# A change to a kernel

A Trainium2 kernel in raw Bass for eight cores. Each change is traced through the code before it is run; then its result is given, and at the end why.

## The inputs

From the reference program:

~~~python
D_MODEL = 1024
BATCH = 2
SEQ = 8192
DEPTH = 2
N_MIXERS = 2
CONV_WIDTH = 31
POOL_WINDOWS = (2, 4, 8, 16)
N_POOL_GROUPS = len(POOL_WINDOWS)
POOL_GROUP_DIM = D_MODEL // N_POOL_GROUPS
D_FF = ((8 * D_MODEL // 3 + 255) // 256) * 256
N_ADA = 6
EPS = 1e-6
N_CONV_LAYERS = (DEPTH + 1) // 2
N_POOL_LAYERS = DEPTH // 2
def setup_inputs(seed: int = 0) -> dict:
    key = jax.random.key(seed)
    ks = iter(jax.random.split(key, 32))
    D, F = D_MODEL, D_FF
    nrm = lambda shape, s: jax.random.normal(next(ks), shape, jnp.float32) * s
    return {
        "x": nrm((BATCH, SEQ, D), 1.0),
        "c": nrm((BATCH, D), 1.0),
        "ada_w": nrm((DEPTH, D, N_ADA * D), 0.5 * D ** -0.5),
        "ada_b": nrm((DEPTH, N_ADA * D), 0.01),
        "norm_mix_g": 1.0 + nrm((DEPTH, D), 0.02),
        "norm_ffn_g": 1.0 + nrm((DEPTH, D), 0.02),
        "conv_w1": nrm((N_CONV_LAYERS, D, 2 * D), D ** -0.5),
        "conv_b1": nrm((N_CONV_LAYERS, 2 * D), 0.01),
        "conv_wdw": nrm((N_CONV_LAYERS, CONV_WIDTH, D), CONV_WIDTH ** -0.5),
        "conv_bdw": nrm((N_CONV_LAYERS, D), 0.01),
        "conv_ln_g": 1.0 + nrm((N_CONV_LAYERS, D), 0.02),
        "conv_ln_b": nrm((N_CONV_LAYERS, D), 0.01),
        "conv_w2": nrm((N_CONV_LAYERS, D, D), D ** -0.5),
        "conv_b2": nrm((N_CONV_LAYERS, D), 0.01),
        "pool_w": nrm((N_POOL_LAYERS, N_POOL_GROUPS, POOL_GROUP_DIM, POOL_GROUP_DIM), POOL_GROUP_DIM ** -0.5),
        "pool_ls": 1.0 + nrm((N_POOL_LAYERS, D), 0.02),
        "ffn_w_gate": nrm((DEPTH, D, F), D ** -0.5),
        "ffn_w_up": nrm((DEPTH, D, F), D ** -0.5),
        "ffn_w_down": nrm((DEPTH, F, D), F ** -0.5),
        "final_g": 1.0 + nrm((D,), 0.02),
    }
~~~

## The kernel

This version passes the check below. Parts that the changes do not touch are left out, as marked.

~~~python
import numpy as np
import contextlib
import concourse.bass as bass
import concourse.mybir as mybir
from concourse.bass_utils import run_bass_kernel_spmd
F32 = mybir.dt.float32
BF16 = mybir.dt.bfloat16
U8 = mybir.dt.uint8
AF = mybir.ActivationFunctionType
ALU = mybir.AluOpType
DSIZE = {F32: 4, BF16: 2, U8: 1}
D = 1024
NCH = 8
FF = 2816
NFC = 22
KW = 31
TOK = 2048
PH = 8
HB = 6
NB = HB + TOK // PH
NT = NB * PH
TB0 = [0, 54, 106, 158, 210]
TNB = [54, 52, 52, 52, 52]
NTL = len(TB0)
TILES = list(range(NTL))
SKIP = {"a1": 0, "a3": 4, "f0": 4, "pm": 4, "f1": 6, "fin": 6}
NG = 8
NM = 5
TAP = NG * NM
PIECES = [(0, 4), (4, 4), (8, 4), (12, 4), (16, 3), (19, 3)]
NP = len(PIECES)
NF = 4
NMAX = PH * max(TNB)
EPS = 1e-6
ADA_BLK = 512
N_ADA_BLK = 6 * D // ADA_BLK
POOL_W = (2, 4, 8, 16)
QB = [12, 13, 13, 13, 13]
BANDC = PH * (13 + 3 * 12 + 3 * 2)
PV = {}
# ... lines 41 to 45 left out
NPV = _o
class Ev:
    def __init__(self, sem, keys, step=1):
        self.sem = sem
        self.at = {k: step * (i + 1) for i, k in enumerate(keys)}
def blocks(k, j):
    lo = SKIP[k] if j == 0 else 0
    return TB0[j] + lo, TNB[j] - lo
def ncols(k, j):
    return PH * blocks(k, j)[1]
def spread(groups, steps):
    out, s = [], 0
    for g in range(groups):
        k = -(-(steps - s) // (groups - g))
        out.append(list(range(s, s + k)))
        s += k
    return out
PE_LEN = {"mods": 5, "bw": 5, "st": 8, "pw1": 16, "conv": 3, "pw2": 8, "g": 8, "u": 8, "dn": 4, "q": 3, "mix": 5}
CHAIN_LEN = {"st": 0, "rt": 32, "rc": 8, "sc": 5, "ln": 7, "q": 9, "mix": 8, "sq": 3, "xb": 3, "y": 4, "mods": 6}
def weave(base, *tracks):
    out = []
    for n, (t, lo, hi) in enumerate([(base, 0, 1)] + list(tracks)):
        w = [(PE_LEN if n == 0 else CHAIN_LEN).get(s[0], 0) for s in t]
        total, at = max(1, sum(w)), 0
        for s, v in zip(t, w):
            out.append((lo + (hi - lo) * (at + (v / 2 if n == 0 else 0)) / total, n, s))
            at += v
    return [s for _, _, s in sorted(out, key=lambda v: v[:2])]
def sq(k, j):
    return [("sq", k, j, c) for c in range(NCH)]
def norm(k, j):
    return [("st", k, j), ("rt", k, j), ("rc", k, j)] + [("sc", k, j, c) for c in range(NCH)]
def lnorm(j):
    return [("st", "a3", j), ("rt", "a3", j), ("rc", "a3", j)] + [("ln", j, c) for c in range(NCH)]
def with_squares(steps, k, j):
    out = []
    for c, s in enumerate(steps):
        out += [s] + ([("sq", k, j, c - 1)] if c else [])
    return out + [("sq", k, j, NCH - 1)]
def ffn_unit(unit, before, k=None):
    dn = [("dn",) + before + (do,) for do in range(NCH)] if before else []
    dn = with_squares(dn, k, before[2]) if k else dn
    if not unit:
        return dn
    out = []
    for fi, share in enumerate(spread(PIECES[unit[1]][1], len(dn))):
        out += [("g",) + unit + (fi,), ("u",) + unit + (fi,)] + [dn[i] for i in share]
    return out
def first_order():
    out = sq("a1", 0) + [("st", "a1", 0), ("rt", "a1", 0), ("rc", "a1", 0), ("mods", 2), ("mods", 3), ("der", 0, "mix")]
    out += [("sc", "a1", 0, c) for c in range(NCH)]
    for j in TILES:
        steps = [("pw1", oc, j) for oc in range(4)]
        for oc in range(4 if j == 0 else 0):
            steps.insert(2 * oc + 1, ("mask", oc))
        if j == 0:
            nxt = sq("a1", 1) + norm("a1", 1)
            steps = [("mods", 0), ("mods", 1), ("der", 0, "sh"), ("bw", 0)] + steps[:4] + [("bw", 1)] + steps[4:]
            out += steps[:8] + nxt[:9] + steps[8:11] + nxt[9:11] + steps[11:] + nxt[11:]
        elif j + 1 < NTL:
            nxt = sq("a1", j + 1) + norm("a1", j + 1)
            out += nxt[:8] + steps[:1] + nxt[8:11] + steps[1:2] + nxt[11:14] + steps[2:3] + nxt[14:17] + steps[3:] + nxt[17:]
        else:
            out += steps
    base = [(oc, j) for oc in range(4, NCH) for j in TILES]
    after = {i: [] for i in range(len(base))}
    for c, at in enumerate(((1, 2), (3, 4), (5, 6), (8, 9), (10, 11), (13, 14), (18, 19))):
        for g in range(NG):
            after[at[g // 4]].append(("conv", c, g))
    for c, at in ((2, 3), (3, 5), (4, 7), (5, 10), (6, 12), (7, 15)):
        for q in range(4):
            after[at + q // 2].append(("cm", c, q))
    for i in range(4, 9):
        after[1 + 4 * (i - 4)] += [("mods", i), ("ada", i + 1)]
    after[5].append(("der", 0, "gm"))
    for i, t in enumerate([("xb", j, c) for j in TILES for c in range(NCH)]):
        after[8 + i // 4].append(t)
    out += [("cm", c, q) for c in range(2) for q in range(4)]
    for i, (oc, j) in enumerate(base):
        out += [("bw", oc // 2)] if j == 0 and oc % 2 == 0 else []
        out += [("pw1", oc, j)] + ([("mask", oc)] if j == 0 else []) + after[i]
    return out + [("conv", NCH - 1, g) for g in range(NG)]
def order():
# ... lines 129 to 151 left out
    before = units[-1]
# ... lines 153 to 168 left out
        steps = ffn_unit(unit, before, k)
# ... lines 170 to 184 left out
        before = unit
# ... lines 186 to 201 left out
def build_nc():
    nc = bass.Bass("TRN2", target_bir_lowering=False)
    x_d = nc.dram_tensor("x", [128, NCH, NT], F32, kind="ExternalInput").ap()
    pv_d = nc.dram_tensor("pv", [128, NPV], F32, kind="ExternalInput").ap()
    adaw_d = nc.dram_tensor("adaw", [2, N_ADA_BLK, 128, NCH * ADA_BLK], F32, kind="ExternalInput").ap()
    w1_d = nc.dram_tensor("w1", [4, 128, NCH * 512], F32, kind="ExternalInput").ap()
    wv_d = nc.dram_tensor("wv", [128, NCH * TAP * PH], F32, kind="ExternalInput").ap()
    w2_d = nc.dram_tensor("w2", [128, NCH * D], F32, kind="ExternalInput").ap()
    wg_d = nc.dram_tensor("wg", [2, 128, NCH * FF], F32, kind="ExternalInput").ap()
    wu_d = nc.dram_tensor("wu", [2, 128, NCH * FF], F32, kind="ExternalInput").ap()
    wd_d = nc.dram_tensor("wd", [2, 128, NFC * D], F32, kind="ExternalInput").ap()
    pw_d = nc.dram_tensor("pw", [128, 4 * 2 * 256], F32, kind="ExternalInput").ap()
    band_d = nc.dram_tensor("band", [128, 4 * BANDC], F32, kind="ExternalInput").ap()
    y_d = nc.dram_tensor("y", [128, NCH, TOK], F32, kind="ExternalOutput").ap()
    with contextlib.ExitStack() as st:
        SB_BYTES = 212480
        sb = st.enter_context(nc.sbuf_tensor("sb", [128, SB_BYTES], U8))
        ps = st.enter_context(nc.psum_tensor("ps", [128, 4096], F32))
        cur = [0]
        def carve(nbytes):
            a = cur[0]
            cur[0] = a + (nbytes + 63) // 64 * 64
            assert cur[0] <= SB_BYTES, ("SBUF overflow", cur[0])
            return a
        def view(off, shape, dt):
            n = int(np.prod(shape)) * DSIZE[dt]
            a = sb[:, off:off + n].bitcast(dt)
            if len(shape) == 2:
                a = a.rearrange("p (a b) -> p a b", a=shape[0])
            elif len(shape) == 3:
                a = a.rearrange("p (a b c) -> p a b c", a=shape[0], b=shape[1])
            return a
        def cols(buf, n):
            return buf[:, :n].rearrange("p (s b) -> p s b", s=PH)
        X = view(carve(NCH * NT * 4), [NCH, NT], F32)
        UV_off = carve(NCH * NT * 2)
        UV = view(UV_off, [NCH, PH, NB], BF16)
        PVS = view(carve(NPV * 4), [NPV], F32)
        MOD = view(carve(2 * 48 * 4), [2, 48], F32)
        DER = view(carve(2 * 6 * 8 * 4), [2, 6, 8], F32)
        CACT = view(carve(8 * 2), [8], BF16)
        CSIL = view(carve(8 * 4), [8], F32)
        SHB = view(carve(8 * 2), [8], BF16)
        B1E = view(carve(16 * 4), [16], F32)
        EQ = view(carve(16 * 2), [16], BF16)
        ONESD = view(carve(128 * 2), [128], BF16)
        EPSB = view(carve(4), [1], F32)
        RS = [view(carve(NMAX * 4), [NMAX], F32) for _ in range(2)]
        TB = [view(carve(NMAX * 4), [NMAX], F32) for _ in range(2)]
        SG = [view(carve(NMAX * 4), [NMAX], F32) for _ in range(2)]
        SLOT = 3 * NCH * NF * 128 * 2
        SQ_BYTES = NCH * 416 * 2
        HA_off = carve(NCH * NT * 2)
        HA = view(HA_off, [NCH, NT], BF16)
        SQF = view(HA_off + SLOT, [NCH, 416], BF16)
        MEAN = view(HA_off + SLOT + SQ_BYTES, [416], F32)
# ... lines 258 to 261 left out
        SQA = view(R_off + NCH * D * 2, [NCH, 416], BF16)
        CM_off = R_off + NCH * D * 2
        CM = [view(CM_off + i * TAP * 256, [TAP, 16, PH], BF16) for i in range(2)]
        UP_off = CM_off + 2 * TAP * 256
        UP = [view(UP_off + i * NG * NB * 2, [NG, NB], BF16) for i in range(3)]
# ... lines 267 to 275 left out
        PW = view(P_off, [4, 2, 256], BF16)
        BAND = view(P_off + 4096, [4, BANDC], BF16)
        Q = [view(P_off + 4096 + 3520 + i * D * 2, [D], BF16) for i in range(5)]
        SQP = view(P_off + 4096 + 3520 + 5 * D * 2, [NCH, 416], BF16)
        assert 4 * BANDC * 2 <= 3520 and 4096 + 3520 + 5 * D * 2 + SQ_BYTES <= SLOT
        ADA_off = carve(NCH * ADA_BLK * 2)
        ADA = view(ADA_off, [NCH, ADA_BLK], BF16)
        ADA4 = [view(o, [NCH, ADA_BLK], BF16) for o in (UV_off + 4 * NT * 2, ADA_off, HA_off, HA_off + NCH * ADA_BLK * 2)]
        HM = view(ADA_off, [NCH, 416], BF16)
        Z_off = carve(2 * NF * 416 * 2)
        Z = [view(Z_off + i * NF * 416 * 2, [NF, 416], BF16) for i in range(2)]
        WV = view(Z_off, [NCH * TAP, PH], BF16)
        PSB = [ps[:, b * 512:(b + 1) * 512] for b in range(8)]
        def pv(name, i=0, n=1):
            return PVS[:, PV[name] + i: PV[name] + i + n]
        def mod_vec(L, v):
            return MOD[:, L, v * 8:(v + 1) * 8]
        def xv(k, j, c):
            t = X[:, c, PH * TB0[j]:PH * (TB0[j] + TNB[j])].rearrange("p (s b) -> p s b", s=PH)
            return t[:, :, TNB[j] - blocks(k, j)[1]:]
        def uv(k, j, c):
            b0, nb = blocks(k, j)
            return UV[:, c, :, b0:b0 + nb]
        ALL = order()
        def of(*kinds):
            return [s for s in ALL if s[0] in kinds]
        PAIR = of("pw1", "g")
        PAIR_I = {s: i for i, s in enumerate(PAIR)}
        OUT = of("conv", "pw2", "dn", "mix")
        OUT_I = {s: i for i, s in enumerate(OUT)}
        ONE = [s for s in ALL if s[0] in ("mods", "bw") or s[:2] == ("st", "a3") or s[0] == "q" and s[3] == 0]
        ONE_I = {s: i for i, s in enumerate(ONE)}
        ZERO = [s for s in ALL if s[0] == "st" or s[0] == "q" and s[3] == 1]
        ZERO_I = {s: i for i, s in enumerate(ZERO)}
        TBS = [s for s in of("sc", "ln") if s[1] != "a1"]
        TBS_I = {s: i for i, s in enumerate(TBS)}
        STS = of("st")
        UNITS = []
# ... lines 314 to 316 left out
        UNIT_I = {u: i for i, u in enumerate(UNITS)}
        RING = [(L, p) for L in (0, 1) for p in range(NP)]
        def sem(name):
            return st.enter_context(nc.semaphore(name))
        d_pv = sem("d_pv")
        d_x = [sem("d_x%d" % j) for j in TILES]
        d_ada4 = [sem("d_ada4_%d" % i) for i in range(4)]
        d_ada = sem("d_ada")
        d_wv = sem("d_wv")
        d_w1 = [sem("d_w1_%d" % i) for i in range(4)]
# ... lines 327 to 349 left out
        dve_const = Ev(sem("dve_const"), range(4))
# ... lines 351 to 364 left out
        def slot_of(L, p):
            return RING.index((L, p)) % 3
        def ring_need(L, p):
            return 16 * (RING.index((L, p)) // 3 + 1)
        def sq_buf(k):
            return {"a1": SQ1, "a3": SQA, "pm": SQP}.get(k, SQF)
        def rs_buf(k):
            return RS[1] if k in ("a3", "pm") else RS[0]
        def last_use(k, j):
            return {"a3": ("ln", j, NCH - 1), "fin": ("y", j, NCH - 1)}.get(k, ("sc", k, j, NCH - 1))
        def b1_col(oc, gate):
            return B1E[:, 4 * (oc // 2) + 2 * gate + oc % 2:][:, :1]
        def pair_banks(s):
            i = PAIR_I[("g",) + s[1:] if s[0] == "u" else s] % 2
            return PSB[2 + 2 * i], PSB[3 + 2 * i]
        def out_bank(s):
            return PSB[6 + OUT_I[s] % 2]
        def part(j, i):
            if i < 0:
                return 0, PH * 2, Q[0]
            return (PH * 2 if j == 0 else 0) + i * PH * QB[j], PH * QB[j], Q[(1 + 4 * j + i) % 5]
        def band_own(j, i, g, lo=0):
            rows = PH * QB[j]
            o = 0 if j else PH * 13 + PH * 12 * (0 if i else 1 + lo)
            return BAND[:rows, g, o:o + rows]
        def band_past(j, i, g):
            o = PH * (13 + 3 * 12) + 16 * (2 if (j, i) == (0, 0) else 1 if j == 0 or (j, i) == (1, 0) else 0)
            return BAND[:part(*past(j, i))[1], g, o:o + 16]
        def past(j, i):
            return (j, i - 1) if i or j == 0 else (j - 1, 3)
        with nc.Block() as block:
            @block.sync
            def _(e):
                def up_load(c):
                    e.wait_ge(dve_u.sem, dve_u.at["pw1", c, NTL - 1])
                    e.wait_ge(dve_mask.sem, dve_mask.at["mask", c])
                    if c == 0:
                        e.wait_ge(pe_stat.sem, pe_stat.at["st", "a1", NTL - 1])
                    if c >= 3:
                        e.wait_ge(d_v[c % 3], 16 * NG * (c // 3))
                    for g in range(NG):
                        e.dma_start(out=UP[c % 3][:, g, :],
                                    in_=UV[16 * g:16 * (g + 1), c].rearrange("p s b -> p (s b)")).then_inc(d_up[c % 3], 16)
                def v_store(c):
                    for g in range(NG):
                        e.wait_ge(act_v.sem, act_v.at["conv", c, g])
                        if g == 0:
                            e.wait_ge(d_up[c % 3], 16 * NG * (c // 3 + 1))
                        e.dma_start(out=UV[16 * g:16 * (g + 1), c, :, 4:NB], in_=UP[c % 3][:, g, 4:NB]).then_inc(d_v[c % 3], 16)
                e.dma_start(out=PVS, in_=pv_d).then_inc(d_pv, 16)
                for j in TILES:
                    if j == 1:
                        e.wait_ge(d_ada4[1], 16)
                    if j in (2, 3):
                        e.wait_ge(d_w1[j - 2], 16)
                    a, b = PH * TB0[j], PH * (TB0[j] + TNB[j])
                    e.dma_start(out=X[:, :, a:b], in_=x_d[:, :, a:b]).then_inc(d_x[j], 16)
                up_load(0)
                for c in range(1, NCH):
                    up_load(c)
                    v_store(c - 1)
                v_store(NCH - 1)
                for j in TILES:
                    b0, nb = blocks("fin", j)
                    a = PH * (b0 - HB)
                    if j in (0, NTL - 1):
                        for c in range(NCH):
# ... lines 432 to 439 left out
            def _(e):
                def ada(i):
                    L, b = divmod(i, N_ADA_BLK)
                    src = adaw_d[L, b].rearrange("p (k c) -> p k c", k=NCH)
                    if i < 4:
                        e.dma_start(out=ADA4[i], in_=src).then_inc(d_ada4[i], 16)
                        return
                    if i == 4:
                        e.wait_ge(pe_mod.sem, pe_mod.at["mods", 1])
                    else:
                        e.wait_ge(pe_mod.sem, pe_mod.at["mods", i - 1])
                    e.dma_start(out=ADA, in_=src).then_inc(d_ada, 16)
                def w1(b):
                    if b == 3:
                        e.wait_ge(pe_pw1.sem, pe_pw1.at["pw1", 3, NTL - 1])
                    e.dma_start(out=W1[b], in_=w1_d[b].rearrange("p (k c) -> p k c", k=NCH)).then_inc(d_w1[b], 16)
                def w2(h):
                    e.wait_ge(pe_pw1.sem, pe_pw1.at["pw1", 7 if h else 1, NTL - 1])
                    if h == 1:
                        e.wait_ge(d_v[(NCH - 1) % 3], 16 * NG * ((NCH - 1) // 3 + 1))
                    a = NCH // 2
                    e.dma_start(out=W2[:, a * h:a * (h + 1), :],
                                in_=w2_d[:, a * h * D:a * (h + 1) * D].rearrange("p (k c) -> p k c", k=a)).then_inc(d_w2[h], 16)
                def weights(L, p):
# ... lines 464 to 467 left out
                    if r == 0:
                        e.wait_ge(pe_pw1.sem, pe_pw1.at["pw1", NCH - 1, NTL - 1])
                    elif r == 1:
                        for c in range(NCH - 3, NCH):
                            e.wait_ge(d_v[c % 3], 16 * NG * (c // 3 + 1))
                        e.wait_ge(pe_out.sem, pe_out.at["conv", NCH - 1, NG - 1])
                    elif r == 2:
                        e.wait_ge(pe_out.sem, pe_out.at["pw2", NTL - 1, NCH - 1])
                        e.wait_ge(pe_stat.sem, pe_stat.at["st", "a3", NTL - 1])
                    elif r == 7:
                        e.wait_ge(pe_out.sem, pe_out.at["mix", NTL - 1, NCH - 1])
                        e.wait_ge(pe_stat.sem, pe_stat.at["st", "pm", NTL - 1])
                    else:
                        e.wait_ge(pe_out.sem, pe_out.at[("dn",) + RING[r - 3] + (NTL - 1, NCH - 1)])
                    off = NCH * 128 * f0
                    e.dma_start(out=g[:, :, :nf * 128],
                                in_=wg_d[L, :, off:off + NCH * nf * 128].rearrange("p (k c) -> p k c", k=NCH)).then_inc(d_rg[0][s], 16)
                    e.dma_start(out=u[:, :, :nf * 128],
                                in_=wu_d[L, :, off:off + NCH * nf * 128].rearrange("p (k c) -> p k c", k=NCH)).then_inc(d_rg[1][s], 16)
                    e.dma_start(out=d[:, :nf, :],
                                in_=wd_d[L, :, f0 * D:(f0 + nf) * D].rearrange("p (f c) -> p f c", f=nf)).then_inc(d_rg[2][s], 16)
                ada(2)
                ada(3)
                e.wait_ge(d_x[0], 16)
                w1(0)
                ada(0)
                ada(1)
                e.wait_ge(d_x[1], 16)
                w1(1)
                e.wait_ge(d_x[NTL - 1], 16)
                e.dma_start(out=WV, in_=wv_d.rearrange("p (a r) -> p a r", r=PH)).then_inc(d_wv, 16)
                w1(2)
                ada(4)
                w1(3)
                w2(0)
                for s in ALL:
                    if s[0] == "ada":
                        ada(s[1])
                    elif s[0] == "w2":
                        w2(s[1])
# ... lines 508 to 514 left out
            def _(e):
                def out_free(s):
                    i = OUT_I[s]
                    if i >= 2:
                        t = OUT[i - 2]
                        if t[0] == "conv":
                            e.wait_ge(act_v.sem, act_v.at[t])
                        else:
                            e.wait_ge(dve_x.sem, dve_x.at[t])
                def pair_free(s):
                    i = PAIR_I[s]
                    if i >= 2:
                        t = PAIR[i - 2]
                        if t[0] == "pw1":
                            e.wait_ge(dve_u.sem, dve_u.at[t])
                        else:
                            e.wait_ge(dve_z.sem, dve_z.at[("u",) + t[1:]])
                def one_free(s):
                    i = ONE_I[s]
                    if i:
                        t = ONE[i - 1]
                        if t[0] == "mods":
                            e.wait_ge(dve_mod.sem, dve_mod.at[t])
                        elif t[0] == "bw":
                            e.wait_ge(dve_b1.sem, dve_b1.at[t])
                        elif t[0] == "q":
                            e.wait_ge(act_q.sem, act_q.at[t])
                        else:
                            e.wait_ge(dve_var.sem, dve_var.at[t[2], 1])
                def zero_free(s):
                    i = ZERO_I[s]
                    if i:
                        t = ZERO[i - 1]
                        if t[0] == "q":
                            e.wait_ge(act_q.sem, act_q.at[t])
                        elif t[1] == "a3":
                            e.wait_ge(act_mean.sem, act_mean.at[t[2]])
                        else:
                            e.wait_ge(act_rt.sem, act_rt.at[("rt",) + t[1:]])
                def mods(s):
                    i = s[1]
                    if i < 4:
                        e.wait_ge(d_ada4[i], 16)
                        w = ADA4[i]
                    else:
                        e.wait_ge(d_ada, 16 * (i - 3))
                        w = ADA
                    one_free(s)
                    for jj in range(4):
                        for kc in range(NCH):
                            m = e.matmul(PSB[1][:, jj:jj + 1], w[:, kc, jj * 128:(jj + 1) * 128],
                                         CACT[:, kc:kc + 1], start=kc == 0, stop=kc == NCH - 1)
                    m.then_inc(pe_mod.sem, 1)
                def shift_bias(s):
                    b = s[1]
                    e.wait_ge(d_w1[b], 16)
                    e.wait_ge(dve_der.sem, dve_der.at[0, "sh"])
                    one_free(s)
                    for jj in range(4):
                        for kc in range(NCH):
                            m = e.matmul(PSB[1][:, jj:jj + 1], W1[b][:, kc, jj * 128:(jj + 1) * 128], SHB[:, kc:kc + 1],
                                         start=kc == 0, stop=kc == NCH - 1)
                    m.then_inc(pe_bw.sem, 1)
                def stat(s):
                    _, k, j = s
                    n = ncols(k, j)
                    if (k, j) == ("a1", 0):
                        e.wait_ge(dve_const.sem, 4)
                    zero_free(s)
                    if k == "a3":
                        one_free(s)
                        for c in range(NCH):
                            e.wait_ge(act_sq.sem, act_sq.at["sq", k, j, c])
                            e.matmul(cols(PSB[0], n), ONESD, uv(k, j, c), start=c == 0, stop=c == NCH - 1)
                    bank = PSB[1] if k == "a3" else PSB[0]
                    for c in range(NCH):
                        e.wait_ge(act_sq.sem, act_sq.at["sq", k, j, c])
                        m = e.matmul(bank[:, :n], ONESD, sq_buf(k)[:, c, :n], start=c == 0, stop=c == NCH - 1)
                    m.then_inc(pe_stat.sem, 1)
                def pw1(s):
                    _, oc, j = s
                    n = ncols("a1", j)
                    a = PH * TB0[j]
                    w = W1[oc // 2]
                    jj = oc % 2
                    if j == 0:
                        e.wait_ge(d_w1[oc // 2], 16)
                    pair_free(s)
                    pa, pg = pair_banks(s)
                    for kc in range(NCH):
                        if oc == 0:
                            e.wait_ge(dve_h.sem, dve_h.at["sc", "a1", j, kc])
                        e.matmul(pa[:, :n], w[:, kc, jj * 128:(jj + 1) * 128], HA[:, kc, a:a + n],
                                 start=kc == 0, stop=kc == NCH - 1)
# ... lines 609 to 612 left out
                def conv(s):
                    _, c, g = s
                    if g == 0:
                        e.wait_ge(d_up[c % 3], 16 * NG * (c // 3 + 1))
                        e.wait_ge(dve_cm.sem, dve_cm.at["cm", c, 3])
                    out_free(s)
                    n = NB - 4
                    for m_ in range(NM):
                        m = e.matmul(out_bank(s)[:, :n], CM[c % 2][:, g * NM + m_].rearrange("p a r -> p (a r)"),
                                     UP[c % 3][:, g, 4 - m_:NB - m_], start=m_ == 0, stop=m_ == NM - 1)
                    m.then_inc(pe_out.sem, 1)
# ... lines 624 to 636 left out
                def gate(s):
                    _, L, p, j, fi = s
                    k = "f%d" % L
                    n = ncols(k, j)
                    pair_free(s)
                    if j == 0 and fi == 0:
                        e.wait_ge(d_rg[0][slot_of(L, p)], ring_need(L, p))
                    for kc in range(NCH):
                        if p == 0 and fi == 0:
                            e.wait_ge(act_tb.sem, act_tb.at["sc", k, j, kc])
                        m = e.matmul(cols(pair_banks(s)[0], n), ring[slot_of(L, p)][0][:, kc, fi * 128:(fi + 1) * 128],
                                     uv(k, j, kc), start=kc == 0, stop=kc == NCH - 1)
                    m.then_inc(pe_g.sem, 1)
                def up(s):
                    _, L, p, j, fi = s
                    k = "f%d" % L
                    n = ncols(k, j)
                    if j == 0 and fi == 0:
                        e.wait_ge(d_rg[1][slot_of(L, p)], ring_need(L, p))
                    for kc in range(NCH):
                        m = e.matmul(cols(pair_banks(s)[1], n), ring[slot_of(L, p)][1][:, kc, fi * 128:(fi + 1) * 128],
                                     uv(k, j, kc), start=kc == 0, stop=kc == NCH - 1)
                    m.then_inc(pe_u.sem, 1)
# ... lines 660 to 673 left out
                def q(s):
# ... lines 675 to 688 left out
                    m.then_inc(pe_q.sem, 1)
                def mix(s):
                    _, j, co = s
                    n = ncols("f1", j)
# ... lines 693 to 732 left out
            def _(e):
                def square(s):
                    _, k, j, c = s
                    n = ncols(k, j)
                    if c == 0:
# ... lines 738 to 741 left out
                        if k == "a1":
                            e.wait_ge(d_x[j], 16)
                        if k == "a3" and j == 0:
                            e.wait_ge(pe_out.sem, pe_out.at["conv", NCH - 1, NG - 1])
                        if k == "f0" and j == 0:
                            e.wait_ge(pe_pw1.sem, pe_pw1.at["pw1", NCH - 1, NTL - 1])
                        if k == "pm" and j == 0:
                            e.wait_ge(pe_out.sem, pe_out.at["dn", 0, NP - 2, NTL - 1, NCH - 1])
# ... lines 750 to 755 left out
                    if k == "f1":
                        e.wait_ge(dve_x.sem, dve_x.at["mix", j, c])
                    if k == "fin":
                        e.wait_ge(dve_x.sem, dve_x.at["dn", 1, NP - 1, j, c])
                    src = uv(k, j, c) if k == "a3" else xv(k, j, c)
                    e.activation(cols(sq_buf(k)[:, c], n), src, AF.Square).then_inc(act_sq.sem, 1)
                def root(s):
# ... lines 763 to 766 left out
                    i = same.index(s)
                    e.wait_ge(pe_stat.sem, pe_stat.at["st", k, j])
                    if i:
                        t = last_use(*same[i - 1][1:])
# ... lines 771 to 782 left out
                def normed(s):
                    _, k, j, c = s
                    n = ncols(k, j)
                    L = 1 if k in ("pm", "f1") else 0
                    mix = k == "pm"
                    gm = DER[:, L, 0 if mix else 3, :]
                    sh = mod_vec(L, 0 if mix else 3)
                    e.wait_ge(dve_tb.sem, dve_tb.at[s])
                    src = cols(TB[TBS_I[s] % 2], n)
                    dst = uv(k, j, c)
                    if k == "pm":
                        if c == 0 and j:
                            e.wait_ge(pe_q.sem, pe_q.at["q", j - 1, 3, 1])
                        a = 0
                        if j == 0:
                            a = PH * 2
                            e.activation(cols(HM[:, c], a), src[:, :, 0:2], AF.Identity, bias=sh[:, c:c + 1],
                                         scale=gm[:, c:c + 1])
                            src = src[:, :, 2:]
                        src = src.rearrange("p s (i b) -> p s i b", i=4)
                        dst = HM[:, c, a:a + 4 * PH * QB[j]].rearrange("p (i s b) -> p s i b", i=4, s=PH)
                    e.activation(dst, src, AF.Identity, bias=sh[:, c:c + 1], scale=gm[:, c:c + 1]).then_inc(act_tb.sem, 1)
                def ln(s):
                    _, j, c = s
                    n = ncols("a3", j)
                    e.wait_ge(dve_tb.sem, dve_tb.at[s])
                    e.activation(uv("a3", j, c), cols(TB[TBS_I[s] % 2], n), AF.Silu, bias=pv("lnb", c),
                                 scale=pv("lng", c)).then_inc(act_tb.sem, 1)
                def sg_free(s):
                    i = PAIR_I[s]
                    if i >= 2:
                        t = PAIR[i - 2]
                        if t[0] == "pw1":
                            e.wait_ge(dve_u.sem, dve_u.at[t])
                        else:
                            e.wait_ge(dve_z.sem, dve_z.at[("u",) + t[1:]])
                    return SG[i % 2]
                def sigmoid(s):
                    _, oc, j = s
                    n = ncols("a1", j)
                    sg = sg_free(s)
                    e.wait_ge(pe_pw1.sem, pe_pw1.at[s])
                    if j == 0 and oc % 2 == 0:
                        e.wait_ge(dve_b1.sem, dve_b1.at["bw", oc // 2])
                    e.activation(sg[:, :n], pair_banks(s)[1][:, :n], AF.Sigmoid, bias=b1_col(oc, 1)).then_inc(act_sg.sem, 1)
                def gate(s):
                    n = ncols("f%d" % s[1], s[3])
                    sg = sg_free(s)
                    e.wait_ge(pe_g.sem, pe_g.at[s])
                    e.activation(sg[:, :n], pair_banks(s)[0][:, :n], AF.Silu).then_inc(act_sg.sem, 1)
                def conv(s):
                    _, c, g = s
                    n = NB - 4
                    e.wait_ge(pe_out.sem, pe_out.at[s])
                    e.activation(UP[c % 3][:, g, 4:NB], out_bank(s)[:, :n], AF.Identity,
                                 bias=pv("bdw", c * NG + g)).then_inc(act_v.sem, 1)
                def x_bias(s):
                    _, j, c = s
                    if (j, c) == (0, 0):
                        e.wait_ge(dve_der.sem, dve_der.at[0, "gm2"])
                    e.wait_ge(dve_h.sem, dve_h.at["sc", "a1", j, c])
                    e.activation(xv("f0", j, c), xv("f0", j, c), AF.Identity, bias=DER[:, 0, 2, c:c + 1]).then_inc(act_xb.sem, 1)
                def q(s):
                    _, j, i, h = s
                    _, rows, buf = part(j, i)
                    e.wait_ge(pe_q.sem, pe_q.at[s])
                    if j:
                        e.wait_ge(pe_out.sem, pe_out.at["mix", j - 1, NCH - 1])
                    e.copy(buf[:rows, h * 512:(h + 1) * 512], PSB[1 - h][:rows, :]).then_inc(act_q.sem, 1)
                e.wait_ge(d_pv, 16)
                e.activation(CSIL, pv("c", 0, 8), AF.Silu).then_inc(act_csil.sem, 1)
                e.wait_ge(dve_const.sem, 3)
                for s in ALL:
                    if s[0] == "sq":
                        square(s)
                    elif s[0] == "rt":
                        root(s)
                    elif s[0] == "sc" and s in TBS_I:
                        if s == ("sc", "f0", 0, 0):
                            e.wait_ge(dve_der.sem, dve_der.at[0, "ffn"])
                        if s == ("sc", "pm", 0, 0):
                            e.wait_ge(dve_der.sem, dve_der.at[1, "gf"])
                        normed(s)
                    elif s[0] == "ln":
                        ln(s)
                    elif s[0] == "pw1":
                        sigmoid(s)
                    elif s[0] == "g":
                        gate(s)
                    elif s[0] == "conv":
                        conv(s)
                    elif s[0] == "xb":
                        x_bias(s)
                    elif s[0] == "q":
                        q(s)
            @block.vector
            def _(e):
                def mod(s):
                    L, b = divmod(s[1], N_ADA_BLK)
                    e.wait_ge(pe_mod.sem, pe_mod.at[s])
                    e.tensor_tensor(MOD[:, L, 4 * b:4 * b + 4], PSB[1][:, 0:4], pv("adab", L * 48 + 4 * b, 4),
                                    ALU.add).then_inc(dve_mod.sem, 1)
                def derive(s):
                    _, L, which = s
                    b = {"sh": 1, "mix": 3, "gm": 5, "ffn": 9, "gf": 11}[which]
                    e.wait_ge(dve_mod.sem, dve_mod.at["mods", L * N_ADA_BLK + b])
                    if which == "sh":
                        e.tensor_copy(SHB, mod_vec(0, 0)).then_inc(dve_der.sem, 1)
                    elif which == "mix":
                        e.scalar_tensor_tensor(DER[:, L, 0, :], mod_vec(L, 1), 1.0, pv("nmg", L * 8, 8), ALU.add,
                                               ALU.mult).then_inc(dve_der.sem, 1)
# ... lines 894 to 903 left out
                def bias(s):
                    b = s[1]
                    e.wait_ge(pe_bw.sem, pe_bw.at[s])
                    e.tensor_tensor(B1E[:, 4 * b:4 * b + 4], PSB[1][:, 0:4], pv("b1", 4 * b, 4), ALU.add).then_inc(dve_b1.sem, 1)
                def recip(s):
                    _, k, j = s
                    n = ncols(k, j)
                    rs = rs_buf(k)
                    if k == "a3":
                        e.wait_ge(act_mean.sem, act_mean.at[j])
                        e.tensor_tensor(rs[:, :n], MEAN[:, :n], MEAN[:, :n], ALU.mult).then_inc(dve_var.sem, 1)
                        e.wait_ge(dve_var.sem, dve_var.at[j, 0])
                        e.tensor_tensor(rs[:, :n], PSB[1][:, :n], rs[:, :n], ALU.subtract).then_inc(dve_var.sem, 1)
                    e.wait_ge(act_rt.sem, act_rt.at[s])
                    e.reciprocal(rs[:, :n // 2], rs[:, :n // 2])
                def recip_rest(s):
                    _, k, j = s
                    n = ncols(k, j)
                    rs = rs_buf(k)
                    e.reciprocal(rs[:, n // 2:n], rs[:, n // 2:n]).then_inc(dve_rs.sem, 1)
                def tb_free(s):
                    i = TBS_I[s]
                    if i >= 2:
                        e.wait_ge(act_tb.sem, act_tb.at[TBS[i - 2]])
                    return TB[i % 2]
                def scaled(s):
                    _, k, j, c = s
                    n = ncols(k, j)
                    if c == 0:
                        e.wait_ge(dve_rs.sem, dve_rs.at["rc", k, j])
                    tb = tb_free(s)
                    e.tensor_tensor(cols(tb, n), xv(k, j, c), cols(rs_buf(k), n), ALU.mult).then_inc(dve_tb.sem, 1)
                def modulated(s):
                    _, k, j, c = s
                    n = ncols(k, j)
                    a = PH * TB0[j]
                    if c == 0:
                        e.wait_ge(dve_rs.sem, dve_rs.at["rc", k, j])
                        if j == 0:
                            e.wait_ge(dve_der.sem, dve_der.at[0, "mix"])
                    e.scalar_tensor_tensor(cols(HA[:, c, a:a + n], n), xv(k, j, c), DER[:, 0, 0, c:c + 1], cols(rs_buf(k), n),
                                           ALU.mult, ALU.mult).then_inc(dve_h.sem, 1)
                def ln(s):
                    _, j, c = s
                    n = ncols("a3", j)
                    if c == 0:
                        e.wait_ge(dve_rs.sem, dve_rs.at["rc", "a3", j])
                    tb = tb_free(s)
                    e.tensor_tensor(cols(tb, n), uv("a3", j, c), cols(MEAN, n), ALU.subtract).then_inc(dve_cen.sem, 1)
                    e.wait_ge(dve_cen.sem, dve_cen.at[s])
                    e.tensor_tensor(tb[:, :n], tb[:, :n], rs_buf("a3")[:, :n], ALU.mult).then_inc(dve_tb.sem, 1)
                def glu(s):
                    _, oc, j = s
                    n = ncols("a1", j)
                    e.wait_ge(act_sg.sem, act_sg.at[s])
                    e.scalar_tensor_tensor(uv("a1", j, oc), cols(pair_banks(s)[0], n), b1_col(oc, 0),
                                           cols(SG[PAIR_I[s] % 2], n), ALU.add, ALU.mult).then_inc(dve_u.sem, 1)
                def mask(s):
                    c = s[1]
                    e.wait_ge(dve_u.sem, dve_u.at["pw1", c, 0])
                    e.tensor_scalar(UV[:, c, :, 0:HB], UV[:, c, :, 0:HB], pv("mask"), None, ALU.mult).then_inc(dve_mask.sem, 1)
                def conv_matrices(s):
                    _, c, q = s
                    n = TAP // 4
                    if c == 0 and q == 0:
                        e.wait_ge(d_wv, 16)
                    if c >= 2:
                        e.wait_ge(pe_out.sem, pe_out.at["conv", c - 2, NG - 1])
                    w = WV[:, c * TAP + q * n:c * TAP + (q + 1) * n, :]
                    e.tensor_tensor(CM[c % 2][:, q * n:(q + 1) * n],
                                    w.rearrange("p a (o r) -> p a o r", o=1).to_broadcast([128, n, 16, PH]),
                                    EQ.rearrange("p (o c r) -> p o c r", o=1, r=1).to_broadcast([128, n, 16, PH]),
                                    ALU.mult).then_inc(dve_cm.sem, 1)
                def product(s):
                    _, L, p, j, fi = s
                    n = ncols("f%d" % L, j)
                    z = Z[UNIT_I[L, p, j] % 2]
                    if s == ("u", 0, 0, 0, 0):
                        e.wait_ge(dve_cm.sem, dve_cm.at["cm", NCH - 1, 3])
                    e.wait_ge(pe_u.sem, pe_u.at[s])
                    g = ("g",) + s[1:]
                    e.wait_ge(act_sg.sem, act_sg.at[g])
                    e.tensor_tensor(z[:, fi, :n], pair_banks(s)[1][:, :n], SG[PAIR_I[g] % 2][:, :n],
                                    ALU.mult).then_inc(dve_z.sem, 1)
                def update(s, k, j, c, gate):
                    n = ncols(k, j)
                    e.wait_ge(pe_out.sem, pe_out.at[s])
                    e.scalar_tensor_tensor(xv(k, j, c), cols(out_bank(s), n), gate, xv(k, j, c), ALU.mult,
                                           ALU.add).then_inc(dve_x.sem, 1)
                def final(s):
                    _, j, c = s
                    n = ncols("fin", j)
                    if c == 0:
                        e.wait_ge(dve_rs.sem, dve_rs.at["rc", "fin", j])
                    e.wait_ge(act_sq.sem, act_sq.at["sq", "fin", j, c])
                    e.scalar_tensor_tensor(xv("fin", j, c), xv("fin", j, c), pv("fing", c), cols(RS[0], n), ALU.mult,
                                           ALU.mult).then_inc(dve_y.sem, 1)
                e.memset(ONESD, 1.0 / D).then_inc(dve_const.sem, 1)
                e.memset(EPSB, EPS).then_inc(dve_const.sem, 1)
                e.wait_ge(d_pv, 16)
                e.tensor_copy(EQ, pv("eq", 0, 16)).then_inc(dve_const.sem, 1)
                e.wait_ge(act_csil.sem, 1)
                e.tensor_copy(CACT, CSIL).then_inc(dve_const.sem, 1)
                for s in ALL:
                    if s[0] == "mods":
                        mod(s)
                    elif s[0] == "bw":
                        bias(s)
                    elif s[0] == "der":
                        derive(s)
                    elif s[0] == "rt":
                        recip(s)
                    elif s[0] == "rc":
                        recip_rest(s)
                    elif s[0] == "sc":
                        scaled(s) if s in TBS_I else modulated(s)
                    elif s[0] == "ln":
                        ln(s)
                    elif s[0] == "pw1":
                        glu(s)
                    elif s[0] == "mask":
                        mask(s)
                    elif s[0] == "cm":
                        conv_matrices(s)
                    elif s[0] == "pw2":
                        if s[2] == 0:
                            e.wait_ge(dve_der.sem, dve_der.at[0, "gm"])
                        e.wait_ge(act_xb.sem, act_xb.at[("xb",) + s[1:]])
                        update(s, "f0", s[1], s[2], DER[:, 0, 1, s[2]:s[2] + 1])
                    elif s[0] == "u":
                        product(s)
                    elif s[0] == "dn":
                        _, L, p, j, do = s
                        if j == 0 and do == 0 and p == 0:
                            e.wait_ge(dve_der.sem, dve_der.at[L, "gf"])
                        update(s, "f%d" % L, j, do, DER[:, L, 4, do:do + 1])
                    elif s[0] == "mix":
                        if s[2] == 0:
                            e.wait_ge(dve_der.sem, dve_der.at[1, "gm2"])
# ... lines 1043 to 1046 left out
def _chunked(v):
    v = np.asarray(v, np.float32)
    lead = v.shape[:-1]
    n = v.shape[-1] // 128
    return np.moveaxis(v.reshape(lead + (n, 128)), -1, 0)
def _kmajor(w):
    K, N = w.shape
    return np.ascontiguousarray(w.reshape(K // 128, 128, N).transpose(1, 0, 2))
def _pool_band(w, nb0, nb, seq_start):
    t0, t1 = (np.arange(n)[None, :] * PH + np.arange(PH)[:, None] for n in (nb0, nb))
    t0, t1 = t0.reshape(-1) - PH * nb0, t1.reshape(-1)
    out = (np.arange(2)[None, :] * PH + np.arange(PH)[:, None]).reshape(-1)
    past = ((out[None, :] - t0[:, None]) < w).astype(np.float32) / w
    gap = t1[None, :] - t1[:, None]
    own = ((gap >= 0) & (gap < w)) / np.where(seq_start, np.minimum(w, t1 + 1), w)[None, :]
    own = own.astype(np.float32) - (gap == 0)
    return past * (0.0 if seq_start else 1.0), own.astype(np.float32)
def _bf16(a):
    u = np.ascontiguousarray(a, np.float32).view(np.uint32).astype(np.uint64)
    u = (u + 0x7FFF + ((u >> 16) & 1)) >> 16 << 16
    return u.astype(np.uint32).view(np.float32)
def prepare_inputs(x, c, ada_w, ada_b, norm_mix_g, norm_ffn_g, conv_w1, conv_b1, conv_wdw, conv_bdw,
# ... lines 1069 to 1072 left out
    B, S, _ = x.shape
# ... lines 1074 to 1096 left out
    def piece_major(w):
        parts = []
        for (f0, nf) in PIECES:
            parts.append(_kmajor(w[:, f0 * 128:(f0 + nf) * 128]).reshape(128, -1))
        return np.concatenate(parts, axis=1)
# ... lines 1102 to 1119 left out
    for core in range(n_cores):
# ... lines 1121 to 1132 left out
        def put(name, arr):
            arr = np.asarray(arr, f).reshape(128, -1)
            pvv[:, PV[name]:PV[name] + arr.shape[1]] = arr
# ... lines 1136 to 1152 left out
def untile(y):
    out = np.empty((TOK // PH, PH, D), np.float32)
    for j in TILES:
        b0, nb = blocks("fin", j)
        a = b0 - HB
        out[a:a + nb] = y[:, :, PH * a:PH * (a + nb)].reshape(128, NCH, PH, nb).transpose(3, 2, 1, 0).reshape(nb, PH, D)
    return out.reshape(TOK, D)
def assemble(results, B, S):
    per_seq = S // TOK
    out = np.empty((B, S, D), np.float32)
    for core, r in enumerate(results):
        b = core // per_seq
        k = core % per_seq
        out[b, k * TOK:(k + 1) * TOK] = untile(r["y"])
    return out
_NC_CACHE = {}
def kernel(**inputs):
    x = inputs["x"]
    B, S, _ = x.shape
    in_maps = prepare_inputs(**inputs)
    if 0 not in _NC_CACHE:
        _NC_CACHE[0] = build_nc()
    res = run_bass_kernel_spmd(_NC_CACHE[0], in_maps, core_ids=list(range(8)))
    return assemble(res.results, B, S)
~~~

## The check

Each version is built for the chip and then run in the instruction-level simulator with its race detector on. The run must end, and the outputs must be finite and agree with the reference within bounds. A version can fail by a data race, a semaphore race, a deadlock, NaN or inf, wrong values, a read of memory that it has not written, or a refusal by the build. The simulator fills memory that was never written with NaN and refuses most reads of bytes that still belong to an earlier tile.

## Change 1, to the kernel above

~~~diff
--- before.py
+++ after.py
@@ -91,17 +91,20 @@
     for fi, share in enumerate(spread(PIECES[unit[1]][1], len(dn))):
         out += [("g",) + unit + (fi,), ("u",) + unit + (fi,)] + [dn[i] for i in share]
     return out
+EARLY = [("pw1", 0, 0), ("pw1", 1, 0)]
 def first_order():
-    out = sq("a1", 0) + [("st", "a1", 0), ("rt", "a1", 0), ("rc", "a1", 0), ("mods", 2), ("mods", 3), ("der", 0, "mix")]
+    out = sq("a1", 0) + [("mods", 2), ("st", "a1", 0), ("rt", "a1", 0), ("rc", "a1", 0), ("mods", 3), ("der", 0, "mix")]
     out += [("sc", "a1", 0, c) for c in range(NCH)]
     for j in TILES:
         steps = [("pw1", oc, j) for oc in range(4)]
-        for oc in range(4 if j == 0 else 0):
-            steps.insert(2 * oc + 1, ("mask", oc))
         if j == 0:
             nxt = sq("a1", 1) + norm("a1", 1)
-            steps = [("mods", 0), ("mods", 1), ("der", 0, "sh"), ("bw", 0)] + steps[:4] + [("bw", 1)] + steps[4:]
-            out += steps[:8] + nxt[:9] + steps[8:11] + nxt[9:11] + steps[11:] + nxt[11:]
+            out += nxt[:8] + EARLY + nxt[8:11] + [("mods", 0), ("mods", 1), ("der", 0, "sh"), ("bw", 0)]
+            out += [("glu",) + t[1:] for t in EARLY]
+        elif j == 1:
+            out += norm("a1", 1)[3:] + [("mask", 0), ("mask", 1)] + steps[:2] + sq("a1", 2) + [("bw", 1)]
+            nxt = norm("a1", 2)
+            out += [("pw1", 2, 0), ("mask", 2), ("pw1", 3, 0), ("mask", 3)] + nxt[:3] + steps[2:3] + nxt[3:7] + steps[3:] + nxt[7:]
         elif j + 1 < NTL:
             nxt = sq("a1", j + 1) + norm("a1", j + 1)
             out += nxt[:8] + steps[:1] + nxt[8:11] + steps[1:2] + nxt[11:14] + steps[2:3] + nxt[14:17] + steps[3:] + nxt[17:]
@@ -414,9 +417,9 @@
                 e.dma_start(out=PVS, in_=pv_d).then_inc(d_pv, 16)
                 for j in TILES:
                     if j == 1:
+                        e.wait_ge(d_ada4[3], 16)
+                    if j == 2:
                         e.wait_ge(d_ada4[1], 16)
-                    if j in (2, 3):
-                        e.wait_ge(d_w1[j - 2], 16)
                     a, b = PH * TB0[j], PH * (TB0[j] + TNB[j])
                     e.dma_start(out=X[:, :, a:b], in_=x_d[:, :, a:b]).then_inc(d_x[j], 16)
                 up_load(0)
@@ -487,12 +490,11 @@
                     e.dma_start(out=d[:, :nf, :],
                                 in_=wd_d[L, :, f0 * D:(f0 + nf) * D].rearrange("p (f c) -> p f c", f=nf)).then_inc(d_rg[2][s], 16)
                 ada(2)
+                e.wait_ge(d_x[0], 16)
                 ada(3)
-                e.wait_ge(d_x[0], 16)
                 w1(0)
                 ada(0)
                 ada(1)
-                e.wait_ge(d_x[1], 16)
                 w1(1)
                 e.wait_ge(d_x[NTL - 1], 16)
                 e.dma_start(out=WV, in_=wv_d.rearrange("p (a r) -> p a r", r=PH)).then_inc(d_wv, 16)
@@ -559,6 +561,8 @@
                     else:
                         e.wait_ge(d_ada, 16 * (i - 3))
                         w = ADA
+                    if s == of("mods")[0]:
+                        e.wait_ge(dve_const.sem, 4)
                     one_free(s)
                     for jj in range(4):
                         for kc in range(NCH):
@@ -578,8 +582,6 @@
                 def stat(s):
                     _, k, j = s
                     n = ncols(k, j)
-                    if (k, j) == ("a1", 0):
-                        e.wait_ge(dve_const.sem, 4)
                     zero_free(s)
                     if k == "a3":
                         one_free(s)
@@ -865,8 +867,10 @@
                         normed(s)
                     elif s[0] == "ln":
                         ln(s)
-                    elif s[0] == "pw1":
+                    elif s[0] == "pw1" and s not in EARLY:
                         sigmoid(s)
+                    elif s[0] == "glu":
+                        sigmoid(("pw1",) + s[1:])
                     elif s[0] == "g":
                         gate(s)
                     elif s[0] == "conv":
@@ -1019,8 +1023,10 @@
                         scaled(s) if s in TBS_I else modulated(s)
                     elif s[0] == "ln":
                         ln(s)
-                    elif s[0] == "pw1":
+                    elif s[0] == "pw1" and s not in EARLY:
                         glu(s)
+                    elif s[0] == "glu":
+                        glu(("pw1",) + s[1:])
                     elif s[0] == "mask":
                         mask(s)
                     elif s[0] == "cm":
~~~

### Trace

1. The diff in order.
- `first_order`: `EARLY` names pw1 (0,0) and (1,0). `("mods", 2)` moves ahead of `st a1 0`. The tile 0 and tile 1 steps are re-laid, and new `("glu", oc, 0)` steps are added. Touched: banks 0 to 5, HA, UV, RS[0], SG.
- Sync queue: x tile 1 waits `d_ada4[3]`, x tile 2 waits `d_ada4[1]`, and the `d_w1` waits go.
- Weight queue: the wait on `d_x[0]` moves before `ada(3)`; the wait on `d_x[1]` goes.
- PE: `dve_const` >= 4 moves from `stat` to the first `mods`.
- ACT and DVE: an EARLY pw1 step is skipped, and the `glu` step calls `sigmoid` or `glu` with the pw1 key.

2. New sequence. Tile 0: sq a1 0 (8), mods 2, st, rt, rc of tile 0, mods 3, der mix, sc a1 0 (8), sq a1 1 (8, `nxt[:8]`), pw1 (0,0), pw1 (1,0), st, rt, rc of tile 1 (`nxt[8:11]`), mods 0, mods 1, der sh, bw 0, glu (0,0), glu (1,0). Tile 1: sc a1 1 (8), masks 0 and 1, pw1 (0,1), (1,1), sq a1 2, bw 1, pw1 (2,0), mask 2, pw1 (3,0), mask 3, st, rt, rc of tile 2, pw1 (2,1), sc 0 to 3, pw1 (3,1), sc 4 to 7. Tile 2 then takes `sq("a1", 3) + norm("a1", 3)`. Each of the 20 pw1 steps with oc below 4 occurs once, each norm once, each mask once. Nothing is dropped or doubled.

3. Does PE read constants before they exist? ONESD and CACT come from DVE with `dve_const` increments. PE's first listed step is mods 2, and `of("mods")[0]` is `("mods", 2)`, so `e.wait_ge(dve_const.sem, 4)` precedes both the first CACT read and the later ONESD read. CACT needs CSIL: ACT emits it before its own wait for 3, and DVE reaches 3 without ACT's squares. No cycle; closed.

4. DMA queues. Sync issues x0 freely. The weight queue issues ada(2), waits x0, then issues ada(3), w1(0), ada(0), ada(1), w1(1), then waits `d_x[4]`. Sync's x1 needs ada(3), and x2 needs ada(1); both are issued before the weight queue's wait on `d_x[4]`. x3 and x4 follow without waits. No loop. The removed waits guard loads into X and W1. X is carved alone. `w1(1)` previously followed x1's arrival, which ordered no compute step against it. The W1 and SQ1 views stand in omitted lines, but neither the old wait nor its removal places a consumer before that load. Since `d_x[j]` is one semaphore per tile, no count can be filled by another transfer.

5. PAIR indices: (0,0)=0, (1,0)=1, (0,1)=2, (1,1)=3, (2,0)=4, (3,0)=5, (2,1)=6. EARLY fill banks 2/3 and 4/5. Could PE overwrite them before the delayed glu? pw1 (0,1) calls `pair_free`, which waits `dve_u.at[("pw1",0,0)]`; pw1 (1,1) waits for (1,0). Because `dve_u` rises when glu has read both banks, this holds however late glu runs. pw1 (2,0) waits for glu (0,1).

6. Do the counters keep meaning? Between EARLY and their glu steps no other pw1 or g step occurs, so ACT and DVE still perform (0,0), (1,0), (0,1), and so on in PAIR order. The `Ev` key lists for `dve_u`, `act_sg` and `pe_pw1` are in omitted lines. If keyed on list order, values 1 and 2 go to EARLY on all engines. The orders of mods (2,3,0,1), der (mix, sh), bw, masks and sc are unchanged. No printed line disagrees.

7. PE waits for glu (0,0): is there a cycle? glu needs `act_sg`; sigmoid (0,0) needs `dve_b1` for bw 0; that needs PE bw 0, which needs `dve_der` sh, mods 1 and `d_w1[0]`. On PE, st a1 1, mods 0, mods 1 and bw 0 all precede pw1 (0,1). st a1 1 needs ACT's sq a1 1, which stands before the sigmoids on ACT. DVE recip a1 1 needs ACT rt a1 1, likewise before the sigmoids. The DVE entries for mods, der, bw come before glu. Every wait points backwards.

8. Next trips. PE pw1 (0,1) reads HA after `dve_h` for sc a1 1; DVE does those right after glu (1,0). Then glu (0,1), glu (1,1), bias bw 1, glu (2,0): PE gives bw 1 before pw1 (2,0), and bw 1 waits `d_w1[1]`. The sigmoid of (2,0) waits bw 1 through `oc % 2 == 0`. The sigmoid of (1,0) has no wait of its own, but ACT has already waited for bw 0, which covers columns 0 to 3 of B1E. DVE's read of B1E follows `act_sg`, so it is ordered behind that same increment.

9. RS[0] is shared by a1 tiles. Root of tile 1 follows sc a1 0 (omitted lines wait through `last_use`, whose `sc` key is printed); those scales precede it on DVE without needing it. Root of tile 2 needs sc a1 1 chunk 7, which DVE runs before masks. `recip` of tile 2 then follows in order on DVE. PSB[0] at st a1 1 waits `act_rt` of tile 0, and at st a1 2 of tile 1. Both complete earlier on ACT.

10. SQ1 is reused per tile. sq a1 1 follows rt a1 0 on ACT, which waits `pe_stat` for tile 0. sq a1 2 follows rt a1 1, which waits for tile 1. Reuse is therefore ordered even without the omitted lines.

11. HA holds ADA4[2] and ADA4[3] in its first 16384 bytes, chunks 0 to 3 at 4192 bytes each. sc a1 0 first waits for der mix, which waits for mods 3 in `dve_mod`, itself behind both PE reads. ADA4[0] covers 8192 of the 8384 bytes of UV chunks 4 and 5; glu for oc 4 comes much later than mods 0. `ada(4)` refills ADA after `pe_mod` mods 1, still the fourth increment.

12. PSB[1]: mods 2, 3, 0, 1, bw 0, bw 1 each wait through `one_free` for the previous reader, in the same relative order as before. The earlier mods 2 has index 0 and needs none.

13. Masks. Mask 0 waits `dve_u` for (0,0), and mask 1 waits for (1,0); both are already on DVE's queue and the wait covers the same-engine hazard. `up_load` waits for pw1 (c,4) and mask c, later than all moved writes. `w1(3)` still waits pw1 (3,4).

14. Legality: the added steps reuse existing instructions and operands. A step named `glu` meets no printed branch on PE or sync. `order` is partly left out, and whether it treats new names specially is not shown; `weave` gives unknown names weight 0.

15. Forecast: no fault found. The riskiest change is leaving EARLY results in banks 2 to 5 while their bias is computed; `pair_free` waiting on `dve_u` closes it, and bw 0 precedes that wait on PE. The remaining doubt lies in omitted `Ev` keys and `order`.

Verdict before the run: it passes the check (chance of passing: 90 in 100).

### Result

The version passed the check. It also gave the right result on a Trainium2 chip.

## Why change 1 passed

A near version failed with a data race:

~~~text
RaceCondition: Single-core race (core 0)
READ(sb) without proper synchronization with prior op WRITE(sb) which is DVE instruction #4, but this READ is only synchronized with DVE instructions through #0.
Prior Instruction I-12516 : DVE TensorCopy out=[dt.bfloat16@sb_set+51264:[[106240, 128], [1, 8]]] in=[dt.float32@sb_set+25648:[[53120, 128], [1, 8]]]  update:S[dve_const]++1
Current Instruction I-433 :  PE Matmult out=[dt.float32@ps_set+512:[[4096, 128], [1, 1]]] in=[dt.bfloat16@sb_set+51264:[[106240, 128], [1, 1]], dt.bfloat16@sb_set+56768:[[106240, 128], [1, 128]]] start_tensor_calc=True stop_tensor_calc=False tile_size=(128, 128) tile_position=(0, 0) 
~~~

From that version to this one:

~~~diff
--- before.py
+++ after.py
@@ -92,4 +92,5 @@
         out += [("g",) + unit + (fi,), ("u",) + unit + (fi,)] + [dn[i] for i in share]
     return out
+EARLY = [("pw1", 0, 0), ("pw1", 1, 0)]
 def first_order():
     out = sq("a1", 0) + [("mods", 2), ("st", "a1", 0), ("rt", "a1", 0), ("rc", "a1", 0), ("mods", 3), ("der", 0, "mix")]
@@ -99,5 +100,6 @@
         if j == 0:
             nxt = sq("a1", 1) + norm("a1", 1)
-            out += nxt[:8] + [("pw1", 0, 0), ("pw1", 1, 0)] + nxt[8:11] + [("mods", 0), ("mods", 1), ("der", 0, "sh"), ("bw", 0)]
+            out += nxt[:8] + EARLY + nxt[8:11] + [("mods", 0), ("mods", 1), ("der", 0, "sh"), ("bw", 0)]
+            out += [("glu",) + t[1:] for t in EARLY]
         elif j == 1:
             out += norm("a1", 1)[3:] + [("mask", 0), ("mask", 1)] + steps[:2] + sq("a1", 2) + [("bw", 1)]
@@ -560,4 +562,6 @@
                         e.wait_ge(d_ada, 16 * (i - 3))
                         w = ADA
+                    if s == of("mods")[0]:
+                        e.wait_ge(dve_const.sem, 4)
                     one_free(s)
                     for jj in range(4):
@@ -579,6 +583,4 @@
                     _, k, j = s
                     n = ncols(k, j)
-                    if (k, j) == ("a1", 0):
-                        e.wait_ge(dve_const.sem, 4)
                     zero_free(s)
                     if k == "a3":
@@ -866,6 +868,8 @@
                     elif s[0] == "ln":
                         ln(s)
-                    elif s[0] == "pw1":
+                    elif s[0] == "pw1" and s not in EARLY:
                         sigmoid(s)
+                    elif s[0] == "glu":
+                        sigmoid(("pw1",) + s[1:])
                     elif s[0] == "g":
                         gate(s)
@@ -1020,6 +1024,8 @@
                     elif s[0] == "ln":
                         ln(s)
-                    elif s[0] == "pw1":
+                    elif s[0] == "pw1" and s not in EARLY:
                         glu(s)
+                    elif s[0] == "glu":
+                        glu(("pw1",) + s[1:])
                     elif s[0] == "mask":
                         mask(s)
~~~

The first TensorEngine compute step is now `("mods", 2)`, ahead of `("st", "a1", 0)`. Its matmul reads `CACT[:, kc:kc + 1]`, which DVE writes in `e.tensor_copy(CACT, CSIL)`, the fourth `dve_const` increment. The line that keeps this right stands in `mods`: `if s == of("mods")[0]: e.wait_ge(dve_const.sem, 4)`. The later `stat` on the same engine reads `ONESD`, from the first increment, and comes after that wait.

The near version kept the wait in `stat`, which now ran too late. Its message fits: I-12516 is a DVE TensorCopy of 8 columns from float32 to bfloat16 with `S[dve_const]++1`, and I-433 is a PE Matmult into `ps_set+512`, the start of `PSB[1]`, reading one column at the same offset 51264. PE was synchronized with DVE only through #0, while the write is #4.

In the kernel before the change, `st a1 0` came before every `mods`, so the wait in `stat` protected both reads. The deciding rule is in a skill page: engines run in parallel and synchronize only through semaphores. The message confirms it for this pair. No chip run of the near version is shown.

The other lines of the diff answer a second fault, which the message does not report and which is read from the code alone. In the near version ACT's sigmoid of (0, 0) waits for `dve_b1` of bw 0, while DVE reaches that bias only after its `glu` of (0, 0), which itself waits for that sigmoid through `act_sg`. The `glu` steps placed after `("bw", 0)` remove this circular wait.

The trace in hindsight. The forecast was right. One sentence of step 5 is false: `glu` does not read both banks. It reads `pair_banks(s)[0]`, and `sigmoid` on ACT reads `pair_banks(s)[1]`. The conclusion of step 5 stands, because `glu` waits for `act_sg` before it raises `dve_u`. Step 3 decides the case: it puts the wait for 4 before the first `CACT` read and finds no cycle through `CSIL`. The last step ranks the delayed results in banks 2 to 5 as the riskiest place; step 7 and the conclusion of step 5 close that, while the near run exposed the place of step 3. Step 6 rests on left-out `Ev` key lists, step 9 partly on the left-out part of `root`, step 10 on an unprinted `SQ1` view, and step 14 on the left-out parts of `order`. The simulator pass settles those doubts for the simulator; the right result on a chip supports the same for that run.

To carry over. When a step is moved ahead of the one that carried an engine's first wait on constants, list what the moved step reads and check that the wait for those writes now stands before it.
